# A change to a kernel

A Trainium2 kernel in raw Bass. Each change is traced through the code before it is run; then its result is given, and at the end why.

## The inputs

From the reference program:

~~~python
D_MODEL = 2048
BATCH = 1
SEQ = 512
DEPTH = 1
Q_BLOCK = 128
HEAD_WIDTH = 128
MLA_HEADS = (D_MODEL // 2) // HEAD_WIDTH
MLA_NOPE_DIM = 128
MLA_ROPE_DIM = 64
MLA_V_DIM = 128
MLA_QK_DIM = MLA_NOPE_DIM + MLA_ROPE_DIM
MLA_Q_RANK = 768
MLA_KV_RANK = 512
MLA_WIDTH = MLA_HEADS * MLA_V_DIM
FOX_HEADS = (D_MODEL // 2) // HEAD_WIDTH
FOX_HEAD_DIM = HEAD_WIDTH
FOX_WIDTH = FOX_HEADS * FOX_HEAD_DIM
D_MIX = MLA_WIDTH + FOX_WIDTH
ROPE_THETA = 10000.0
NORM_EPS = 1e-6
IN_SPLITS = (MLA_Q_RANK, MLA_KV_RANK, MLA_ROPE_DIM, MLA_WIDTH,
             FOX_WIDTH, FOX_WIDTH, FOX_WIDTH, FOX_HEADS, FOX_WIDTH)
D_IN = (MLA_Q_RANK + MLA_KV_RANK + MLA_ROPE_DIM + MLA_WIDTH
        + 4 * FOX_WIDTH + FOX_HEADS)
D_MIX_2 = D_MODEL
RMS_EPS = 1e-6
NEG_INF = -1e30
TINY = 1e-30
WIDTH_A = D_MIX_2 // 2
HEAD_DIM_A = 128
N_HEADS_A = WIDTH_A // HEAD_DIM_A
N_KV_A = 2
GROUP_A = N_HEADS_A // N_KV_A
KV_A = N_KV_A * HEAD_DIM_A
CMP_BLOCK = 32
CMP_STRIDE = 16
CMP_HIDDEN = 256
def setup_inputs(seed=0):
    out = dict(first_inputs(seed))
    for name, value in second_inputs(seed + 1).items():
        if name != "x":
            out[name + "_2"] = value
    return out
def setup_inputs(seed=0):
    import zlib
    import numpy as np
    out = dict(_drawn_inputs(seed))
    spreads = {}
    factors = {'g_q_latent': 8.0,
     'g_kv_latent': 7.053,
     'g_post': 4.019,
     'cmp_k_w1_2': 3.95,
     'cmp_k_w2_2': 3.97,
     'cmp_k_pos_2': 8.0,
     'cmp_v_pos_2': 6.965,
     'sinks_2': 27.795,
     'norm_g_2': 8.0,
     'final_g_2': 32.801}
    for name, (base, spread) in spreads.items():
        noise = np.random.default_rng([zlib.crc32(name.encode()), seed]).standard_normal(out[name].shape)
        drawn = base * np.exp(spread * noise) if base else spread * noise
        out[name] = __import__('jax').numpy.asarray(drawn.astype(out[name].dtype))
    for name, factor in factors.items():
        out[name] = (out[name] * factor).astype(out[name].dtype)
    return out
~~~

## The kernel

This version passes the check below. Parts that the changes do not touch are left out, as marked.

~~~python
import math
from contextlib import ExitStack
import concourse.bass as bass
from concourse import mybir
import numpy as np
F32 = mybir.dt.float32
F32R = mybir.dt.float32r
BF16 = mybir.dt.bfloat16
I32 = mybir.dt.int32
ALU = mybir.AluOpType
ACT = mybir.ActivationFunctionType
AX = mybir.AxisListType
S = 512
P = 128
NQ = S // P
D = 2048
KT = D // P
QR_T, KV_T = 6, 4
NHEAD = 8
NPAIR = 8
NCMP, JB = 31, 32
EPS = 1e-6
NEG = -1e30
# ... lines 24 to 29 stand in the diff
U_LAT = U_GATE + 12
# ... lines 31 to 37 stand in the diff
U_Q0 = U_GA + 2
U_W2 = U_Q0 + 2
U_A = U_W2 + 3
U_KVB = U_A + 4 * (NHEAD - 1)
U_B = U_KVB + 4
U_OUT2 = U_B + 4 * NPAIR
U_END = U_OUT2 + 32
# ... lines 45 to 48 left out
N_MLA = N_G6 + 2
N_OUT1 = N_MLA + 28
N_CMPIN = N_OUT1 + 16
# ... lines 52 to 63 left out
BANDED = 896
# ... lines 65 to 70 left out
TOKENS = (slice(0, 256), slice(256, 512))
# ... lines 72 to 75 left out
class At:
    def __init__(self, base, lap=0, per=0):
        self.base, self.lap, self.per = base, lap, per
    def __call__(self, more=0):
        return self.base + more + self.lap * self.per if self.per else self.base + more
    def on(self, more):
        return At(self.base + more, self.lap, self.per)
    def slot(self):
# ... lines 84 to 93 stand in the diff
        _build(nc, t, ctx)
def _build(nc, d, ctx):
    base = -(-nc.sbuf_base // 32) * 32
    arena = nc.sbuf_usable_end - base
    at = {"next": base}
    def place(name, shape, dtype=F32, offset=None):
        size = int(np.prod(shape[1:])) * (2 if dtype == BF16 else 4)
        if offset is None:
            offset = at["next"]
            at["next"] = offset + -(-size // 32) * 32
        at[name] = offset
        assert offset + size <= base + arena, (name, offset + size - base - arena)
        return nc.alloc_sbuf_tensor_at(name, shape, dtype, offset=offset)
    raw = [place(f"raw{s}", [P, 1024]) for s in range(SLOTS)]
    wh = [place(f"wh{s}", [P, 1024], F32R) for s in range(SLOTS)]
    wl = [place(f"wl{s}", [P, 1024], F32R) for s in range(SLOTS)]
    xh = place("xh", [P, KT, S], F32R)
    xl = place("xl", [P, KT, S], F32R)
    o = place("o", [P, KT, S])
    rb = place("rb", [P, S])
    y = place("y", [P, S])
    yv = place("yv", [P, S])
    e_t = place("e_t", [P, S])
    gate = place("gate", [P, S])
    prob = place("prob", [P, 2 * BANDED])
    pth = place("pth", [P, 2 * BANDED], F32R)
    ptl = place("ptl", [P, 2 * BANDED], F32R)
    ident = place("ident", [P, P])
    ones = place("ones", [P, P])
# ... lines 123 to 131 left out
    stage = at["next"]
    acc = place("acc", [P, S], offset=at["prob"])
# ... lines 134 to 136 left out
    def pair(name, shape, offset=None):
# ... lines 138 to 154 left out
    cum = place("cum", [NHEAD, S], offset=at["prob"] + 5120)
    lf = pair("lf", [P, NQ, NHEAD], offset=at["pth"])
    zf = place("zf", [P, 3, 32], offset=at["prob"])
    ang = [e_t, y, gate]
# ... lines 159 to 164 left out
    qr = [place("qr_a", [P, S], F32R), place("qr_b", [P, S], F32R)]
    cosq, sinq = place("cosq", [P, S]), place("sinq", [P, S])
    rkv = place("rkv", [P, S], offset=at["prob"] + 5120)
    rq = place("rq", [P, S], offset=at["gate"])
# ... lines 169 to 174 stand in the diff
    cos2 = place("cos2", [P, S])
    sin2 = place("sin2", [P, S])
    vcp = place("vcp", [96, 2, P], F32R)
    gat = place("gat", [P, NQ, 24])
    kv0 = at["next"]
    def group_kv(g, where):
        def both(name, shape, first, second):
            return place(name + "_h", shape, F32R, first), place(name + "_l", shape, F32R, second)
        end = where + 4352
        last = at["ptl"] + 5120 if g else end + 10240
        ksx = both(f"ks{g}", [P, 32 + S], where, where + 2176)
        return {"ksx": ksx, "kc": [part[:, 0:32] for part in ksx], "ks": [part[:, 32:32 + S] for part in ksx],
                "kw": both(f"kw{g}", [P, S], end, end + 2048),
                "vs": both(f"vs{g}", [P, NQ, P], end + 4096, end + 6144),
# ... lines 189 to 195 left out
    blk = place("blk", [P, JB // 2, 64], offset=kv0 + 16640)
# ... lines 197 to 205 left out
    oh = [place("oh0", [P, KT, 256], offset=kv0 + 4096), place("oh1", [P, KT, 256], offset=at["xh"])]
# ... lines 207 to 214 left out
        return cvec[:, cv[name][0] + j:cv[name][0] + j + w]
    def bank(name):
        return ctx.enter_context(nc.psum_tensor(name, [P, S], F32))
# ... lines 218 to 223 stand in the diff
    raw_full = [sem(f"raw_full{s}") for s in range(SLOTS)]
    w_hi, w_lo, w_used = sem("w_hi"), sem("w_lo"), sem("w_used")
    cvec_in, consts_in, x_in = sem("cvec_in"), sem("consts_in"), [sem(f"x_in{i}") for i in range(9)]
    pos_in, tri_in, tab2_in = sem("pos_in"), sem("tri_in"), sem("tab2_in")
    x_hi, x_lo, sq_done, sq_used = sem("x_hi"), sem("x_lo"), sem("sq_done"), sem("sq_used")
    acc_ready, sum_done, ms_done, rs_done, rb_done = (sem("acc_ready"), sem("sum_done"), sem("ms_done"),
                                                      sem("rs_done"), sem("rb_done"))
    y_done, ev_act, r_done = sem("y_done"), sem("ev_act"), sem("r_done")
    vt_done = sem("vt_done")
    s_done, nm_done, p_exp, p_norm = sem("s_done"), sem("nm_done"), sem("p_exp"), sem("p_norm")
    pn_tile, pn_head = sem("pn_tile"), sem("pn_head")
    inv_done, p_wide = sem("inv_done"), sem("p_wide")
    pt_done, pt_hi, pt_lo, pv_done, o_done = (sem("pt_done"), sem("pt_hi"), sem("pt_lo"), sem("pv_done"),
                                              sem("o_done"))
    sc_done, pc_exp, pc_norm, ptc_done, ptc_hi, ptc_lo = (sem("sc_done"), sem("pc_exp"), sem("pc_norm"),
                                                          sem("ptc_done"), sem("ptc_hi"), sem("ptc_lo"))
    red, tab, lfs, lft, cumd = sem("red"), sem("tab"), sem("lfs"), sem("lft"), sem("cumd")
    lat_act, cumh, cum_out = sem("lat_act"), sem("cumh"), sem("cum_out")
    bias_in, bias_masked = sem("bias_in"), sem("bias_masked")
    xn_in, xn_done, xn_out = sem("xn_in"), sem("xn_done"), sem("xn_out")
    xn_in2 = sem("xn_in2")
    xr1_in, xr1c_in, x_added = sem("xr1_in"), sem("xr1c_in"), [sem(f"x_added{i}") for i in range(4)]
    gad, hact, hdve, hpe, fin, stored = sem("gad"), sem("hact"), sem("hdve"), sem("hpe"), sem("fin"), sem("stored")
    blk_made, blk_hi, blk_lo, hid_turned = sem("blk_made"), sem("blk_hi"), sem("blk_lo"), sem("hid_turned")
    prescaled, fin_pool = sem("prescaled"), sem("fin_pool")
    kraw_in, kr_roped, kr_hi = sem("kraw_in"), sem("kr_roped"), sem("kr_hi")
# ... lines 250 to 255 stand in the diff
    four_done, raw_first, first_hi, first_lo = sem("four_done"), sem("raw_first"), sem("first_hi"), sem("first_lo")
    block = ctx.enter_context(nc.Block())
    @block.sync
    def _(sp):
        sp.dma_start(cvec[:, :n], d["cvec"]).then_inc(cvec_in, 16)
        def x_part(i):
            tiles = slice(X_PARTS[i], X_PARTS[i + 1])
            sp.dma_start(o[:, tiles, :], d["xt"][:, tiles, :]).then_inc(x_in[i], 16)
        def first_unit(u):
            sp.dma_start(raw[u % SLOTS][:, :], d["w"][u, :, :]).then_inc(raw_full[u % SLOTS], 16)
        sp.dma_start(raw[0][:, 0:512], d["w"][0, :, 0:512]).then_inc(raw_first, 16)
        x_part(0)
        sp.dma_start(raw[0][:, 512:1024], d["w"][0, :, 512:1024]).then_inc(raw_full[0], 16)
# ... lines 269 to 272 left out
        for i in range(5, 9):
            sp.wait_ge(w_lo, i - 4)
            x_part(i)
            first_unit(i - 1)
# ... lines 277 to 290 stand in the diff
                    sp.wait_ge(fin_pool, hf * POOL_TILES + j1)
                else:
                    sp.wait_ge(fin, hf * (KT - POOL_TILES) + j1 - POOL_TILES)
                sp.dma_start(d["out"][:, hf, j0:j1, :], oh[hf][:, j0:j1, :]).then_inc(stored, 16)
        sp.wait_ge(stored, 16 * 2 * len(STORES))
    @block.gpsimd
    def _(g):
# ... lines 298 to 302 left out
        for h in range(NHEAD):
# ... lines 304 to 309 left out
                    w = P * (t + 1)
                    g.dma_start(d["decay"][:, ROW[t]:ROW[t] + w], cum[:, 0:w]).then_inc(cum_out, 16)
                g.wait_ge(cum_out, 16 * NQ)
# ... lines 313 to 324 stand in the diff
            g.dma_start(d["xn"][:, k0:k0 + 4, :], o[:, k0:k0 + 4, :]).then_inc(xn_out, 16)
        for j in range(ADDED, KT):
            if j >= ADDED + 4:
                x_is_added(j - 4)
            g.wait_ge(scaled, j + 1 - ADDED)
            g.dma_start(o[:, j, :], d["xt"][:, j, :], accum_op=ALU.add).then_inc(x_added[j % 4], 16)
# ... lines 331 to 337 left out
        g.wait_ge(r_done, N_KVB)
        g.dma_start(cos2[:, :], d["cos_b"]).then_inc(tab2_in, 16)
        g.dma_start(sin2[:, :], d["sin_b"]).then_inc(tab2_in, 16)
        g.wait_ge(o_done, 32)
        for j in range(2):
            g.dma_start(xr2[j][:, :], d["xn"][:, j, :]).then_inc(xn_in if j == 0 else xn_in2, 16)
        with g.Fori(0, KT // 2 - 1) as i:
            for j in range(2):
                g.wait_ge(y_done, N_OUT2 + 1 + j + i * 2)
# ... lines 347 to 349 left out
        for hf in range(2):
            g.wait_ge(rb_done, 5 + hf)
            for j in range(POOL_TILES):
                g.tensor_tensor(oh[hf][:, j, :], o[:, j, TOKENS[hf]], rb[:, TOKENS[hf]], ALU.mult).then_inc(fin_pool, 1)
    def three(pe, out, ah, al, bh, bl, first, last, shared=False):
        pe.matmul(out, ah, bh, start=first, stop=False, skip_group_check=shared)
        pe.matmul(out, ah, bl, start=False, stop=False, skip_group_check=shared)
        return pe.matmul(out, al, bh, start=False, stop=last, skip_group_check=shared)
    def unit(pe, u, tiles, out, first, last, operand=(xh, xl), ready=None, free=None, used=True):
        s = u.slot()
        pe.wait_ge(w_lo, u(1))
        if free is not None:
            pe.wait_ge(y_done, free)
# ... lines 363 to 368 left out
        if used:
            ins.then_inc(w_used, 1)
    def half(pe, u, n_at, h, free, ready=None, into=None):
        unit(pe, u, [(i, 8 * h + i) for i in range(8)], (into or pj[n_at % 2])[:, :], h == 0, h == 1,
             ready=ready, free=free if h == 0 else None)
# ... lines 374 to 391 left out
    def pe_out(pe, a, vv, first=True, last=True, outs_done=None):
        if first and outs_done is not None:
            pe.wait_ge(o_done, outs_done)
# ... lines 395 to 401 left out
    def pe_turn_v(pe, strip, into=px, rests=1):
        pe.wait_ge(y_done, strip)
        pe.wait_ge(r_done, strip - rests)
# ... lines 405 to 407 left out
    def pe_together(pe, u, n_at, steps, count, order=NATURAL, strips=(0, 1)):
        for j in steps:
            pe.wait_ge(x_lo, count + j + 1)
            for s in strips:
                at_ = At(u + 2 * (j // 8) + s)
                if j % 8 == 0:
                    pe.wait_ge(w_lo, at_(1))
                if j == 0 and n_at + s >= 2:
                    pe.wait_ge(y_done, n_at + s - 1)
# ... lines 417 to 419 left out
                if j % 8 == 7:
                    ins.then_inc(w_used, 1)
    def pe_four(pe, u0, count, outs, summed, halved=False):
        for u in range(8):
            steps = [(2 * u + a, s) for a in range(2) for s in range(4)]
            slot = (u0 + u) % SLOTS
# ... lines 426 to 469 left out
    def pe_values(pe, u0, first):
        for u in range(8):
            slot = (u0 + u) % SLOTS
# ... lines 473 to 488 left out
            for i, (j, t) in enumerate(steps):
# ... lines 490 to 496 left out
                if first and j == KT - 1 and t == 0:
                    pe.wait_ge(consts_in, 16 * 5)
                    pe.wait_ge(sq_used, KT)
                    for t_ in range(NQ):
                        end = pe.matmul(px[:, t_:t_ + 1], acc[:, P * t_:P * t_ + P], ones[:, 0:1], start=t_ == 0,
# ... lines 502 to 529 left out
    def _(pe):
# ... lines 531 to 534 left out
        half(pe, At(8), 0, 0, None, into=po)
        pe_spread(pe, 0, (px,))
        half(pe, At(9), 0, 1, None, into=po)
# ... lines 538 to 562 left out
        def fox(h, last):
            u, n = lap(h), N_FOX + 3 * h + 3
            for s in range(8 if last else 6):
                if s == 0:
                    pe.wait_ge(r_done, n - 1)
# ... lines 568 to 616 left out
        def mla(p, u, n_, steps):
            a = A_MLA + 2 * p
            pe.wait_ge(r_done, n_(-3))
# ... lines 620 to 635 left out
            pe.wait_ge(r_done, n_(-1) if steps else n_(0))
# ... lines 637 to 649 left out
            else:
                pe_together(pe, U_OUT1, N_OUT1, range(11, 13), 2 * KT - 6, EARLY)
# ... lines 652 to 657 left out
        pe.wait_ge(y_done, n0(5))
        with pe.Fori(0, 3) as p:
            mla(p, At(U_MLA + 8, p, 8), At(N_MLA + 7, p, 7), True)
        mla(3, At(U_OUT1), At(N_OUT1), False)
        for steps, strips in ((range(13, 15), (0,)), (range(13, 15), (1,)), (range(15, KT), (0, 1))):
# ... lines 663 to 671 stand in the diff
        pe_spread(pe, 1, (po,))
        for i in range(WARM_MID):
            pe.matmul(px[:, :], ones[:, :], gate[:, :], start=True, stop=True)
        pe_four(pe, U_CMPIN, 3 * KT - 6, sb, summed=(4, 0))
        for s in range(8):
            half(pe, At(U_KV + s), N_KV + s // 2, s % 2, (N_KV - 4 if s < 4 else N_KV - 1 + s // 2))
        def turn_hidden(which):
# ... lines 679 to 682 left out
        def w1_unit(i):
# ... lines 684 to 687 left out
            pe.wait_ge(w_lo, u(1))
# ... lines 689 to 694 left out
            ins.then_inc(w_used, 1)
# ... lines 696 to 703 left out
        def gate_half(h):
            u = At(U_GA + h)
            pe.wait_ge(w_lo, u(1))
            if h == 0:
                pe.wait_ge(y_done, N_GA - 1)
# ... lines 709 to 715 left out
            ins.then_inc(w_used, 1)
# ... lines 717 to 725 left out
        pe.wait_ge(w_lo, u(1))
        pe.wait_ge(r_done, N_A)
# ... lines 728 to 732 left out
        ins.then_inc(w_used, 1)
# ... lines 734 to 739 left out
        def a_head(h, g_, u, n_):
            kv = kvg[g_]
            a = A_A + 2 * h
            pe.wait_ge(r_done, n_(-1))
# ... lines 744 to 891 left out
    def act_hi(a, u, cols=1024):
        s = u.slot()
        a.wait_ge(raw_full[s], (u.round() + 1) * 16)
        if u.per or u.base >= SLOTS:
            a.wait_ge(w_used, u(1 - SLOTS))
        a.activation(wh[s][:, :cols], raw[s][:, :cols], ACT.Copy).then_inc(w_hi, 1)
# ... lines 898 to 900 left out
    def act_part_v(a, turned, dst, src=px):
# ... lines 902 to 914 left out
        cols = slice(ROW[3], ROW[3] + S)
# ... lines 916 to 930 left out
    def _(a):
# ... lines 932 to 1010 left out
        def two_strips(u, evac, more=()):
            act_hi(a, u.on(2))
            act_hi(a, u.on(3))
            evac(0)
            act_hi(a, u.on(4))
            act_hi(a, u.on(5))
            for m in more:
                act_hi(a, u.on(m))
            evac(1)
# ... lines 1020 to 1047 left out
        a.wait_ge(w_used, U_G6 + 3)
        lat_hi(range(8))
        a.wait_ge(w_used, U_G6 + 4)
        lat_hi(range(8, QR_T + KV_T))
        act_gate(a, N_G6 + 1, y[:, :])
        def mla_evacs(n_, k_):
            if k_ in (2, 6):
                return
            if k_ == 3:
                a.wait_ge(y_done, n_(3) + 1)
                a.activation(qr[0][0:64, :], y[0:64, :], ACT.Copy)
                a.activation(qr[1][64:128, :], y[64:128, :], ACT.Copy).then_inc(ev_act, 1)
# ... lines 1060 to 1079 left out
        def out_hi(tiles):
            for j in tiles:
                a.activation(xh[:, j, :], o[:, j, :], ACT.Copy).then_inc(x_hi, 1)
        def mla(p, u, n_, steps):
# ... lines 1084 to 1086 left out
            else:
                a.wait_ge(w_used, U_OUT1)
                a.wait_ge(o_done, 12)
# ... lines 1090 to 1107 left out
            else:
                a.wait_ge(o_done, 14)
                out_hi(EARLY[8:10])
                a.wait_ge(o_done, 15)
# ... lines 1112 to 1128 left out
        with a.Fori(0, 3) as p:
            mla(p, At(U_MLA + 8, p, 8), At(N_MLA + 7, p, 7), True)
        mla(3, At(U_OUT1), At(N_OUT1), False)
        out_hi(EARLY[13:15])
        for j in range(2):
            act_hi(a, At(U_OUT1 + 4 + j))
        a.wait_ge(o_done, 16)
        out_hi(EARLY[15:])
        def out_square(n_, src):
# ... lines 1138 to 1156 stand in the diff
            if j < ADDED:
                a.wait_ge(xn_done, j + 1)
            else:
                a.wait_ge(x_added[j % 4], 16 * (j // 4 + (j % 4 >= ADDED)))
            a.activation(xh[:, j, :], o[:, j, :], ACT.Copy, scale=c("g_2", j)).then_inc(x_hi, 1)
            if j >= 2:
                a.wait_ge(sq_used, KT + j - 1)
            a.activation(sq[j % 2][:, :], o[:, j, :], ACT.Square).then_inc(sq_done, 1)
            if j in (5, 7, 9, 11):
                act_hi(a, At(U_CMPIN + (j + 3) // 2))
        act_hi(a, At(U_CMPIN + 8))
        act_rms(a, 4)
        act_hi(a, At(U_CMPIN + 9))
        def blocks_hi(i):
            a.wait_ge(blk_made, i + 1)
            a.activation(blkp[i // 2][:, 16 * (i % 2):16 * (i % 2) + 16, 0:64], blk[:, :, :], ACT.Copy).then_inc(blk_hi, 1)
# ... lines 1173 to 1191 left out
        def hidden_tanh(which):
            a.wait_ge(w_used, U_KVV + 12 * which + 12)
            a.activation(hsum[:, :], sb[which][64:128, 0:256], ACT.Copy).then_inc(low_out, 1)
# ... lines 1195 to 1213 left out
        a.activation(gat[:, :, :], px[:, :].rearrange("p (t d) -> p t d", t=NQ)[:, :, 0:24], ACT.Tanh,
                     scale=0.5).then_inc(ev_act, 1)
# ... lines 1216 to 1219 left out
        a.wait_ge(w_used, U_W2 + 1)
        a.activation(kvg[0]["kc"][0][:, :], px[:, 0:32], ACT.Copy)
        a.activation(kvg[1]["kc"][0][:, :], px[:, 32:64], ACT.Copy).then_inc(hact, 1)
        act_hi(a, At(U_W2 + 2))
        a.wait_ge(hpe, 1)
        a.activation(vcp[:, :, :], px[0:96, 0:256].rearrange("p (g d) -> p g d", g=2), ACT.Copy).then_inc(hact, 1)
        act_hi(a, At(U_A))
        act_hi(a, At(U_A + 1))
        def a_head(h, g_, u, n_, last):
# ... lines 1229 to 1240 left out
            a.activation(ptc[:, :], px[0:96, :], ACT.Copy).then_inc(ptc_hi, 1)
# ... lines 1242 to 1327 left out
    def lo(v_, u, cols=1024):
        s = u.slot()
        v_.wait_ge(w_hi, u(1))
        v_.tensor_tensor(wl[s][:, :cols], raw[s][:, :cols], wh[s][:, :cols].bitcast(F32), ALU.subtract)\
          .then_inc(w_lo, 1)
    def take(v_, n_, bank_, used, times, dst, done=w_used):
        v_.drain()
        v_.wait_ge(done, used)
        src = pj[bank_] if isinstance(bank_, int) else bank_
        v_.tensor_tensor(dst, src[:, :], times[:, :], ALU.mult).then_inc(y_done, 1)
    def take_rope(v_, bank_, used, cos_, sin_, half_, dst, rows=P, done=w_used):
        v_.drain()
        v_.wait_ge(done, used)
        src = pj[bank_] if isinstance(bank_, int) else bank_
# ... lines 1342 to 1354 left out
    def rest_v(v_, n_, pr, src=px):
# ... lines 1356 to 1362 left out
    def maxima(v_, i, scale, biased=False):
# ... lines 1364 to 1372 left out
    def divide(v_, i, times=None, tile_done=None, tiles=NQ):
        v_.drain()
        v_.wait_ge(p_exp, 4 * i + 4)
        ins = v_.reciprocal(rinv[:, 0:4], lsum[:, 0:4])
# ... lines 1377 to 1399 left out
    def o_at(reg):
        if isinstance(reg, int):
            return o[:, reg, :]
        return o[:, bass.ds(reg, 1), :].rearrange("p a n -> p (a n)")
# ... lines 1404 to 1416 left out
    def token_rms(v_, i, c0=0, c1=NQ):
# ... lines 1418 to 1433 left out
    def _(v_):
# ... lines 1435 to 1569 left out
        def two_strips(u, evac, more=()):
            lo(v_, u.on(2))
            lo(v_, u.on(3))
            evac(0, u(2))
            lo(v_, u.on(4))
            lo(v_, u.on(5))
            for m in more:
                lo(v_, u.on(m))
            evac(1, u(4))
# ... lines 1579 to 1600 left out
        for first, laps, into in ((0, 3, acc), (3, 1, sq[0])):
            with v_.Fori(first, first + laps) as i:
                def evac(j, used):
                    take(v_, None, (N_LAT + j) % 2, used, rb,
                         lat[:, bass.ds(i * 2 + j, 1), :].rearrange("p a n -> p (a n)"))
                    lat_evac(N_LAT + j + i * 2, into)
# ... lines 1607 to 1636 left out
        def mla_take(k_, used, first=False):
# ... lines 1638 to 1644 left out
        def rest_of(n_, k_):
            if k_ == 3:
                v_.drain()
                v_.wait_ge(ev_act, n_(3) + 1)
                v_.tensor_tensor(qr[0][64:128, :], y[0:64, :], qr[0][0:64, :].bitcast(F32), ALU.subtract)
                v_.tensor_tensor(qr[1][0:64, :], y[64:128, :], qr[1][64:128, :].bitcast(F32), ALU.subtract)\
                  .then_inc(r_done, 1)
# ... lines 1652 to 1682 left out
        def mla(p, u, n_, steps, first=False):
# ... lines 1684 to 1732 left out
            else:
# ... lines 1734 to 1736 left out
                v_.memset(acc[:, :], 0.0)
                for j in range(2):
                    lo(v_, At(U_OUT1 + 4 + j))
            head_out(v_, i + 1, o_at(p * 2 + 1), o_at(p * 2 + 1))
        mla(0, At(U_MLA + 8), At(N_MLA + 7), True, True)
        with v_.Fori(1, 3) as p:
            mla(p, At(U_MLA + 8, p, 8), At(N_MLA + 7, p, 7), True)
        mla(3, At(U_OUT1), At(N_OUT1), False)
        out_lo(range(15, KT))
        def add_square(n_):
# ... lines 1747 to 1774 stand in the diff
            if j >= ADDED:
                ins.then_inc(scaled, 1)
        def residual(j):
            v_.drain()
            v_.wait_ge(xr1_in if j < 2 else xr1c_in, 16)
            v_.tensor_tensor(o[:, j, :], o[:, j, :], xr1[:, j, :] if j < 2 else xr1c[:, 0, :], ALU.add)\
# ... lines 1781 to 1795 left out
        v_.tensor_tensor(acc[:, :], sq[0][:, :], sq[1][:, :], ALU.add).then_inc(sq_used, 2)
        scale_tile(5)
        scale_tile(6)
        new_rest(3)
        scale_tile(7)
        square_in(2, KT)
# ... lines 1802 to 1807 stand in the diff
            new_rest(j)
            square_in(j - 1, KT)
            if j in (6, 8, 10, 12):
                lo(v_, At(U_CMPIN + j // 2 + 1))
        square_in(KT - 1, KT)
        v_.drain().then_inc(acc_ready, 1)
        lo(v_, At(U_CMPIN + 8))
        rms_ms(v_, 4, D)
        rms_rb(v_, 4, rb)
        v_.wait_ge(tab2_in, 32)
        v_.tensor_tensor(cos2[:, :], cos2[:, :], rb[:, :], ALU.mult)
        v_.tensor_tensor(sin2[:, :], sin2[:, :], rb[:, :], ALU.mult)
        lo(v_, At(U_CMPIN + 9))
        def take_cmp(j):
            b = sb[j]
            used, done = (j + 1, four_done) if j < 3 else (U_CMPIN + 8, w_used)
# ... lines 1824 to 1827 left out
            v_.drain().then_inc(r_done, 1)
# ... lines 1829 to 1834 left out
        def blocks(i):
# ... lines 1836 to 1838 left out
            for g_ in range(2):
                src = cmp_in[i // 2][:, g_, :].rearrange("p (c j) -> p c j", j=16)
# ... lines 1841 to 1844 left out
        def blocks_lo(i):
# ... lines 1846 to 1848 left out
            v_.tensor_tensor(blkp[i // 2][:, half_, 64:128], blk[:, :, :], blkp[i // 2][:, half_, 0:64].bitcast(F32),
                             ALU.subtract).then_inc(blk_lo, 1)
# ... lines 1851 to 1859 left out
        v_.wait_ge(blk_zero, 1)
# ... lines 1861 to 1871 left out
        def hidden_lo(which):
            v_.drain()
            v_.wait_ge(hact, 2 * which + 2)
            v_.scalar_tensor_tensor(hidp[1][:, which, :, :], sb[2 + which][:, 0:P].rearrange("p (m c) -> p m c", m=2),
                                    0.5, hidp[0][:, which, :, :].bitcast(F32), ALU.mult, ALU.subtract).then_inc(hdve, 1)
        def hidden_sum(which):
            v_.wait_ge(low_out, which + 1)
            v_.tensor_tensor(hsum[:, :], hsum[:, :], sb[which][0:64, 0:256], ALU.add).then_inc(low_in, 1)
            v_.drain()
            v_.wait_ge(hact, 2 * which + 1)
            v_.scalar_tensor_tensor(hid[:, :], hide[:, :], 1.0, hsum[:, :], ALU.add, ALU.mult).then_inc(gad, 1)
        def lo_gate(h):
            s = (U_GA + h) % SLOTS
            v_.wait_ge(w_hi, U_GA + h + 1)
# ... lines 1886 to 1888 left out
            v_.tensor_copy(tiles[0][:, :, 32:56], tiles[1][:, :, 0:24].bitcast(F32)).then_inc(w_lo, 1)
# ... lines 1890 to 2083 left out
        last = NPAIR - 2
# ... lines 2085 to 2089 left out
        def out2(first, i, banks=(pj[N_OUT2 % 2], pj[1 - N_OUT2 % 2])):
            def evac(j, used):
                v_.drain()
                v_.wait_ge(xn_in if j == 0 else xn_in2, 16 * (first // 2 + 1) + i * 16)
                v_.wait_ge(w_used, used)
                v_.tensor_tensor(o_at(first + j + i * 2), banks[j][:, :], xr2[j][:, :], ALU.add)\
                  .then_inc(y_done, 1)
                add_square(N_OUT2 + 1 - 4 + first + j + i * 2)
# ... lines 2098 to 2105 left out
        def scale_out(hf):
            for j in range(POOL_TILES, KT):
                v_.scalar_tensor_tensor(oh[hf][:, j, :], o[:, j, TOKENS[hf]], c("g_fin", j),
                                        (po, sb[3])[hf][:, 0:256], ALU.mult, ALU.mult).then_inc(fin, 1)
        def last_evac(hf, j):
            v_.wait_ge(part_done, 2 * hf + j + 1)
            v_.tensor_tensor(o[:, 14 + j, TOKENS[hf]], last_bank[hf][j][:, 0:256], xr2[j][:, TOKENS[hf]], ALU.add)\
              .then_inc(y_done, 1)
        for hf in range(2):
# ... lines 2115 to 2118 left out
            v_.wait_ge(ev_act, N_OUT2 + KT - 4 - 1 + 2 * hf)
            v_.tensor_tensor(acc[:, TOKENS[hf]], acc[:, TOKENS[hf]], e_t[:, TOKENS[hf]], ALU.add)
            v_.drain().then_inc(acc_ready, 1)
# ... lines 2122 to 2130 left out
def kernel(**inputs):
# ... lines 2132 to 2137 left out
    units = []
# ... lines 2139 to 2203 left out
    both = [np.concatenate([64 * p + r(64), 64 * (p + 8) + r(64)]) for p in range(NPAIR)]
    for p in range(NPAIR):
        strip(w2, off[9] + both[p])
        strip(w2, off[12] + both[p])
# ... lines 2208 to 2215 stand in the diff
    sgn64 = np.where(part % 64 < 32, -1, 1).astype(f)
    sgn128 = np.where(part < 64, -1, 1).astype(f)
    tok = r(S).astype(f)
    ang_a = (tok[None, :] * inv128[part % 64][:, None]).astype(f)
# ... lines 2220 to 2256 left out
~~~

## The check

Each version is built for the chip and then run in the instruction-level simulator with its race detector on. The run must end, and the outputs must be finite and agree with the reference within bounds. A version can fail by a data race, a semaphore race, a deadlock, NaN or inf, wrong values, a read of memory that it has not written, or a refusal by the build. The simulator fills memory that was never written with NaN and refuses most reads of bytes that still belong to an earlier tile. The race detector takes semaphore waits and drains, with what follows from them, as order. Queue order serves between TensorE's matmuls and transposes, except in the row-tile case below; on another engine it does not order a compute instruction's write after an earlier compute instruction's read, whatever the distance. It also counts as data races, when nothing orders them, two engines on one PSUM bank and 32-partition quadrant, reads included; two matmuls from different row tiles of one tiling mode into one bank and quadrant; and two Pool instructions in which different Q7 cores both read or both write the same 16 partitions, the cores being counted from each operand's start partition. A wait on an engine's compute instruction covers its earlier compute instructions. Most reads of SBUF or PSUM bytes last written under another tensor's name are refused, padding included.

## Change 1, to the kernel above

~~~diff
--- before.py
+++ after.py
@@ -24,6 +24,8 @@
 LEAST = -3e38
 SLOTS = 4
 LEAD = 2
+PAIRS = 5
+FEWER = 4 * PAIRS
 U_MISC = 0
 U_FOX = 2
 U_GATE = U_FOX + 8 * NHEAD
@@ -31,7 +33,8 @@
 U_G6 = U_LAT + 20
 U_MLA = U_G6 + 4
 U_OUT1 = U_MLA + 32
-U_CMPIN = U_OUT1 + 32
+U_PAIRS = U_OUT1 + 12
+U_CMPIN = U_PAIRS + 8 * 5
 U_KV = U_CMPIN + 8
 U_KVV = U_KV + 8
 U_GA = U_KVV + 24
@@ -84,10 +87,14 @@
         assert self.per % SLOTS == 0
         return self.base % SLOTS
     def round(self):
-        r = self.base // SLOTS
+        r = (self.base - FEWER if self.base >= U_CMPIN else self.base) // SLOTS
         return r + self.lap * (self.per // SLOTS) if self.per else r
 def lap(h):
     return 16 + 6 * h + (8 if h > 3 else 0)
+def conv(q, i=0):
+    return U_PAIRS + 8 * q + i
+def pair_unit(q, m):
+    return U_PAIRS + 4 * q + m
 def build(nc, t):
     ctx = ExitStack()
     with ctx:
@@ -169,6 +176,16 @@
     qb = pair("qb", [P, S], offset=at["xh"] + 12 * 2048)
     kb = pair("kb", [P, S], offset=at["xh"] + 14 * 2048)
     vb = (place("vb_h", [P, NQ, P], F32R, at["pth"] + 5120), place("vb_l", [P, NQ, P], F32R, at["ptl"] + 5120))
+    chunks = [at["rb"] + 6144 * i for i in (0, 2, 3, 4)] + [stage + 6144 * i for i in range(4)]
+    th = [place(f"th{i}", [P, 3, 256], F32R, chunks[i]) for i in range(8)]
+    tl = [place(f"tl{i}", [P, 3, 256], F32R, chunks[i] + 3072) for i in range(8)]
+    tf = [place(f"tf{i}", [P, 3, 256], offset=chunks[i] + 3072) for i in range(8)]
+    wsum = place("wsum", [P, 1024], offset=stage + 24576)
+    p1 = place("p1", [P, 256], offset=at["gate"])
+    p16 = place("p16", [P, 256], offset=at["gate"] + 1024)
+    p15 = place("p15", [P, 256], offset=at["rb"] + 30720)
+    assert at["e_t"] == at["rb"] + 6144 and at["gate"] == at["rb"] + 8192 and at["prob"] == at["rb"] + 10240
+    assert at["ptl"] + 6144 == at["rb"] + 30720
     xr1 = place("xr1", [P, 2, S], offset=at["y"])
     xr1c = place("xr1c", [P, 1, S], offset=stage + 8192)
     at["next"] = stage
@@ -218,6 +235,9 @@
     sb = [bank(f"scores{i}") for i in range(4)]
     pj = [bank(f"strip{i}") for i in range(2)]
     po, px = bank("outputs"), bank("odds")
+    def pair_banks(q):
+        return (sb[0], sb[1], sb[2]) if q % 2 == 0 else (pj[N_OUT1 % 2], pj[1 - N_OUT1 % 2], po)
+    pair_from = (raw[2], wsum, raw[2], raw[3], raw[0], wsum, raw[1])
     last_bank = ((pj[N_OUT2 % 2], pj[1 - N_OUT2 % 2]), (sb[0], sb[1]))
     def sem(name):
         return ctx.enter_context(nc.semaphore(name))
@@ -250,6 +270,8 @@
     scaled, part_done = sem("scaled"), sem("part_done")
     low_out, low_in = sem("low_out"), sem("low_in")
     warm = sem("warm")
+    t_made, t_hi, t_lo, t4_hi, t4_lo = sem("t_made"), sem("t_hi"), sem("t_lo"), sem("t4_hi"), sem("t4_lo")
+    s_made, p1_out, w_part = sem("s_made"), sem("p1_out"), sem("w_part")
     blk_zero = sem("blk_zero")
     diag_done, spread = sem("diag_done"), sem("spread")
     vg_hi, vg_lo = sem("vg_hi"), sem("vg_lo")
@@ -277,14 +299,30 @@
             if i == 5:
                 for dst, name in ((ident, "ident"), (ones, "ones"), (mrow, "mrow"), (mwin, "mwin"), (maskc, "maskc")):
                     sp.dma_start(dst[:, :], d[name]).then_inc(consts_in, 16)
-        with sp.Fori(2, U_END // SLOTS) as r:
-            for s in range(SLOTS):
-                sp.wait_ge(w_lo, r * SLOTS + (s + 1 - SLOTS))
-                sp.dma_start(raw[s][:, :], d["w"][bass.ds(r * SLOTS + s, 1), :, :].rearrange("a p n -> p (a n)"))\
-                  .then_inc(raw_full[s], 16)
+        def loads(first, end, fewer):
+            with sp.Fori(first, end) as r:
+                for s in range(SLOTS):
+                    sp.wait_ge(w_lo, r * SLOTS + (s + 1 - SLOTS))
+                    sp.dma_start(raw[s][:, :],
+                                 d["w"][bass.ds(r * SLOTS + (s - fewer), 1), :, :].rearrange("a p n -> p (a n)"))\
+                      .then_inc(raw_full[s], 16)
+        def load(u, fewer):
+            sp.wait_ge(w_lo, u + 1 - SLOTS)
+            sp.dma_start(raw[u % SLOTS][:, :], d["w"][u - fewer, :, :]).then_inc(raw_full[u % SLOTS], 16)
+        loads(2, U_PAIRS // SLOTS, 0)
+        for u in range(U_PAIRS // SLOTS * SLOTS, U_PAIRS + SLOTS):
+            load(u, 0)
+        for q_ in range(1, PAIRS):
+            for m in range(4):
+                u = pair_unit(q_, m)
+                sp.wait_ge(w_lo, conv(q_ - 1, (4, 4, 5, 8)[m]))
+                sp.dma_start(raw[u % SLOTS][:, :], d["w"][u, :, :]).then_inc(raw_full[u % SLOTS], 16)
+        whole = -(-U_CMPIN // SLOTS)
+        for u in range(U_CMPIN, whole * SLOTS):
+            load(u, FEWER)
+        loads(whole, U_END // SLOTS, FEWER)
         for u in range(U_END // SLOTS * SLOTS, U_END):
-            sp.wait_ge(w_lo, u + 1 - SLOTS)
-            sp.dma_start(raw[u % SLOTS][:, :], d["w"][u, :, :]).then_inc(raw_full[u % SLOTS], 16)
+            load(u, FEWER)
         for hf in range(2):
             for j0, j1 in STORES:
                 if j0 < POOL_TILES:
@@ -313,12 +351,13 @@
             g.wait_ge(bias_in, 16 * (h + 1))
             g.dma_start(mfox[:, :], d["decay"][h:h + 1, :].to_broadcast((P, CAUSAL)), accum_op=ALU.add)\
              .then_inc(bias_masked, 16)
-        g.wait_ge(o_done, 16)
-        g.memset(blk[:, :, :], 0.0).then_inc(blk_zero, 1)
+        g.wait_ge(w_used, conv(PAIRS - 1, 5))
         g.dma_start(xr1[:, :, :], d["xt"][:, 0:2, :]).then_inc(xr1_in, 16)
         g.dma_start(xr1c[:, :, :], d["xt"][:, 2:3, :]).then_inc(xr1c_in, 16)
         g.dma_start(cos2[:, :], d["cos_a"]).then_inc(tab2_in, 16)
         g.dma_start(sin2[:, :], d["sin_a"]).then_inc(tab2_in, 16)
+        g.wait_ge(w_used, conv(PAIRS - 1, 6))
+        g.memset(blk[:, :, :], 0.0).then_inc(blk_zero, 1)
         def x_is_added(j):
             g.wait_ge(x_added[j % 4], 16 * (j // 4 + (j % 4 >= ADDED)))
         def xn_store(k0):
@@ -663,9 +702,37 @@
             pe_together(pe, U_OUT1, N_OUT1, steps, 2 * KT - 6, EARLY, strips)
         for s in range(4):
             half(pe, At(U_OUT1 + 4 + s), N_OUT1 + s // 2, s % 2, None, into=sb[s // 2])
-        with pe.Fori(1, KT // 2 - 1) as i:
-            for s in range(4):
-                half(pe, At(U_OUT1 + 4 + s, i, 4), N_OUT1 + s // 2, s % 2, N_OUT1 + 1 + s // 2 + i * 2)
+        for s in range(4):
+            half(pe, At(U_OUT1 + 8 + s), N_OUT1 + s // 2, s % 2, N_OUT1 + 1 + s // 2)
+        def product(q, i, out, first, bh, bl):
+            pe.wait_ge(w_lo, conv(q, 8 if i == 6 else i + 1))
+            slot = conv(q, i) % SLOTS
+            for k_ in range(8):
+                cols = slice(P * k_, P * k_ + P)
+                ins = three(pe, out[:, 0:256], wh[slot][:, cols], wl[slot][:, cols], bh(k_), bl(k_),
+                            first and k_ == 0, k_ == 7, True)
+            ins.then_inc(w_used, 2 if i == 6 else 1)
+        def of_x(first, tokens):
+            return lambda k_: xh[:, first + k_, tokens], lambda k_: xl[:, first + k_, tokens]
+        def of_t(j):
+            return lambda k_: th[k_][:, j, :], lambda k_: tl[k_][:, j, :]
+        for q_ in range(PAIRS):
+            bx, bz, by = pair_banks(q_)
+            pe.wait_ge(y_done, N_OUT1 + 2 * q_ + 4)
+            product(q_, 0, bx, True, *of_x(0, TOKENS[0]))
+            if q_ == 0:
+                pe.wait_ge(t_lo, 8)
+            product(q_, 1, bz, True, *of_t(0))
+            product(q_, 2, by, True, *of_t(1))
+            pe.wait_ge(p1_out, q_ + 1)
+            product(q_, 3, bx, False, *of_x(8, TOKENS[0]))
+            pe.wait_ge(w_part, 3 * q_ + 2)
+            product(q_, 4, by, False, *of_t(2))
+            product(q_, 5, bz, False, *of_x(8, TOKENS[1]))
+            pe.wait_ge(w_part, 3 * q_ + 3)
+            if q_ == 0:
+                pe.wait_ge(t4_lo, 2)
+            product(q_, 6, by, False, *of_x(0, TOKENS[1]))
         pe_token_sums(pe, 3, N_OUT1 + KT)
         for i in range(2):
             pe.matmul(sb[3][:, :], ones[:, :], rb[:, :], start=True, stop=True)
@@ -1138,19 +1205,80 @@
             a.wait_ge(y_done, n_ + 1)
             a.activation(e_t[:, :], src, ACT.Square).then_inc(ev_act, 1)
         a.activation(nms[:, 8:9], c("invf"), ACT.Sqrt)
-        for j in range(2):
+        def square_of(j):
             out_square(N_OUT1 + j, o[:, j, :])
-        with a.Fori(0, KT // 2 - 2) as i:
-            two_strips(At(U_OUT1 + 4, i, 4), lambda j: out_square(
-                N_OUT1 + 2 + j + i * 2, o[:, bass.ds(2 * i + 2 + j, 1), :].rearrange("p a n -> p (a n)")))
-        def last_square(j):
-            if j == 0:
-                out_square(N_OUT1 + KT - 2, o[:, KT - 2, :])
+        def t_tile(k_):
+            a.wait_ge(t_made, k_ + 1)
+            a.activation(th[k_][:, :, :], tf[k_][:, :, :], ACT.Copy).then_inc(t_hi, 1)
+        def plain_hi(m):
+            act_hi(a, At(U_OUT1 + m))
+        def pair_hi(q, i):
+            if q == PAIRS:
+                act_hi(a, At(U_CMPIN + i))
                 return
-            a.wait_ge(acc_ready, 3)
-            a.wait_ge(w_used, U_CMPIN)
-            a.activation(e_t[:, :], pj[1 - N_OUT1 % 2][:, :], ACT.Square).then_inc(ev_act, 1)
-        two_strips(At(U_CMPIN - 4), last_square, more=(6,))
+            if i in (0, 3, 6):
+                u = pair_unit(q, {0: 0, 3: 1, 6: 3}[i])
+                a.wait_ge(raw_full[u % SLOTS], (u // SLOTS + 1) * 16)
+            else:
+                a.wait_ge(s_made, 4 * q + {1: 1, 4: 2, 2: 3, 5: 4}[i])
+            a.wait_ge(w_used, conv(q, i - 3))
+            a.activation(wh[conv(q, i) % SLOTS][:, :], pair_from[i][:, :], ACT.Copy).then_inc(w_hi, 2 if i == 6 else 1)
+        def last_tile(b):
+            a.wait_ge(w_used, U_PAIRS)
+            a.activation(xh[:, 4 * b:4 * b + 4, TOKENS[1]], o[:, 8 + 4 * b:12 + 4 * b, TOKENS[0]], ACT.Copy)\
+             .then_inc(t4_hi, 1)
+        plain_hi(6)
+        t_tile(0)
+        square_of(0)
+        t_tile(1)
+        plain_hi(7)
+        square_of(1)
+        t_tile(2)
+        t_tile(3)
+        plain_hi(8)
+        square_of(2)
+        plain_hi(9)
+        t_tile(4)
+        t_tile(5)
+        square_of(3)
+        plain_hi(10)
+        plain_hi(11)
+        t_tile(6)
+        t_tile(7)
+        square_of(4)
+        for i in range(3):
+            pair_hi(0, i)
+        square_of(5)
+        for q_ in range(PAIRS):
+            bx, _, _ = pair_banks(q_)
+            j = 6 + 2 * q_
+            pair_hi(q_, 3)
+            if q_ == 0:
+                last_tile(0)
+            else:
+                square_of(j - 2)
+            a.wait_ge(w_used, conv(q_, 1))
+            a.wait_ge(y_done, N_OUT1 + j)
+            a.activation(p1[:, :], bx[:, 0:256], ACT.Copy).then_inc(p1_out, 1)
+            pair_hi(q_, 4)
+            if q_ == 0:
+                last_tile(1)
+            else:
+                a.wait_ge(r_done, N_OUT1 + j - 1)
+                square_of(j - 1)
+            pair_hi(q_, 5)
+            pair_hi(q_, 6)
+            a.wait_ge(w_used, conv(q_, 4))
+            a.activation(o[:, j, TOKENS[0]], bx[:, 0:256], ACT.Copy)
+            for i in range(3 if q_ < PAIRS - 1 else 2):
+                pair_hi(q_ + 1, i)
+        a.drain()
+        square_of(KT - 2)
+        a.wait_ge(r_done, N_OUT1 + KT - 1)
+        a.activation(e_t[:, TOKENS[1]], o[:, KT - 1, TOKENS[1]], ACT.Square)
+        a.wait_ge(y_done, N_OUT1 + KT)
+        a.activation(e_t[:, TOKENS[0]], o[:, KT - 1, TOKENS[0]], ACT.Square).then_inc(ev_act, 1)
+        act_hi(a, At(U_CMPIN + 2))
         act_root(a, 3)
         act_hi(a, At(U_CMPIN + 3))
         for j in range(KT):
@@ -1747,28 +1875,142 @@
             v_.drain()
             v_.wait_ge(ev_act, n_)
             v_.tensor_tensor(acc[:, :], acc[:, :], e_t[:, :], ALU.add).then_inc(r_done, 1)
-        def out1(first, i, last=False, banks=(pj[N_OUT1 % 2], pj[1 - N_OUT1 % 2])):
-            def evac(j, used):
-                v_.drain()
-                if last and j == 1:
-                    v_.wait_ge(ev_act, N_OUT1 + KT)
-                v_.wait_ge(w_used, used)
-                v_.tensor_copy(o_at(first + j + i * 2), banks[j][:, :]).then_inc(y_done, 1)
-                if last and j == 1:
-                    v_.drain().then_inc(r_done, 1)
-                else:
-                    add_square(N_OUT1 + 1 + first + j + i * 2)
-                if last and j == 0:
-                    v_.drain().then_inc(acc_ready, 1)
-            return evac
-        for j in range(2):
-            out1(0, 0)(j, U_OUT1 + 3 + j)
-        two_strips(At(U_OUT1 + 4), out1(2, 0, banks=sb[0:2]))
-        with v_.Fori(1, KT // 2 - 2) as i:
-            two_strips(At(U_OUT1 + 4, i, 4), out1(2, i))
-        two_strips(At(U_CMPIN - 4), out1(14, 0, True), more=(6,))
+        def out1(j):
+            src = sb[j - 2] if j in (2, 3) else pj[(N_OUT1 + j) % 2]
+            v_.drain()
+            v_.wait_ge(w_used, U_OUT1 + (3 + j if j < 2 else 2 + 2 * j))
+            v_.tensor_copy(o[:, j, :], src[:, :]).then_inc(y_done, 1)
+        def out1_square(j):
+            add_square(N_OUT1 + 1 + j)
+        def t_of(k_):
+            early, late = TOKENS
+            v_.tensor_tensor(tf[k_][:, 0, :], o[:, k_, late], o[:, k_, early], ALU.subtract)
+            v_.tensor_tensor(tf[k_][:, 2, :], o[:, 8 + k_, late], o[:, k_, late], ALU.subtract)
+            v_.drain()
+            v_.tensor_tensor(tf[k_][:, 1, :], o[:, 8 + k_, late], tf[k_][:, 0, :], ALU.subtract)
+            v_.drain()
+            v_.tensor_tensor(o[:, 8 + k_, early], o[:, 8 + k_, early], tf[k_][:, 1, :], ALU.subtract).then_inc(t_made, 1)
+        def t_rest(k_):
+            v_.wait_ge(t_hi, k_ + 1)
+            v_.tensor_tensor(tl[k_][:, :, :], tf[k_][:, :, :], th[k_][:, :, :].bitcast(F32), ALU.subtract)\
+              .then_inc(t_lo, 1)
+        def last_rest(b):
+            v_.wait_ge(t4_hi, b + 1)
+            hi = xh[:, 4 * b:4 * b + 4, TOKENS[1]]
+            v_.tensor_tensor(xl[:, 4 * b:4 * b + 4, TOKENS[1]], o[:, 8 + 4 * b:12 + 4 * b, TOKENS[0]], hi.bitcast(F32),
+                             ALU.subtract).then_inc(t4_lo, 1)
+        def plain_lo(m):
+            lo(v_, At(U_OUT1 + m))
+        def pair_lo(q, i):
+            if q == PAIRS:
+                lo(v_, At(U_CMPIN + i))
+                return
+            slot = conv(q, i) % SLOTS
+            v_.wait_ge(w_hi, conv(q, 8 if i == 6 else i + 1))
+            v_.tensor_tensor(wl[slot][:, :], pair_from[i][:, :], wh[slot][:, :].bitcast(F32), ALU.subtract)\
+              .then_inc(w_lo, 2 if i == 6 else 1)
+        def loaded(q, m):
+            u = pair_unit(q, m)
+            v_.wait_ge(raw_full[u % SLOTS], (u // SLOTS + 1) * 16)
+        def first_sums(q):
+            loaded(q, 2)
+            loaded(q, 3)
+            v_.tensor_tensor(wsum[:, :], raw[0][:, :], raw[1][:, :], ALU.add).then_inc(s_made, 1)
+            loaded(q, 0)
+            v_.tensor_tensor(raw[0][:, :], raw[2][:, :], raw[0][:, :], ALU.subtract).then_inc(s_made, 1)
+        def third_sum(q):
+            v_.drain()
+            v_.tensor_tensor(raw[2][:, :], wsum[:, :], raw[2][:, :], ALU.subtract).then_inc(s_made, 1)
+        def fourth_sum(q):
+            v_.drain()
+            loaded(q, 1)
+            v_.tensor_tensor(wsum[:, :], raw[3][:, :], raw[2][:, :], ALU.subtract).then_inc(s_made, 1)
+        t_of(0)
+        t_of(1)
+        out1(0)
+        plain_lo(6)
+        t_rest(0)
+        out1_square(0)
+        out1(1)
+        plain_lo(7)
+        t_rest(1)
+        out1_square(1)
+        t_of(2)
+        t_of(3)
+        t_rest(2)
+        plain_lo(8)
+        t_rest(3)
+        out1(2)
+        out1_square(2)
+        plain_lo(9)
+        t_of(4)
+        t_of(5)
+        t_rest(4)
+        out1(3)
+        out1_square(3)
+        t_rest(5)
+        plain_lo(10)
+        t_of(6)
+        plain_lo(11)
+        t_of(7)
+        t_rest(6)
+        out1(4)
+        out1_square(4)
+        t_rest(7)
+        pair_lo(0, 0)
+        first_sums(0)
+        pair_lo(0, 1)
+        third_sum(0)
+        pair_lo(0, 2)
+        fourth_sum(0)
+        out1(5)
+        out1_square(5)
+        for q_ in range(PAIRS):
+            bx, bz, by = pair_banks(q_)
+            j = 6 + 2 * q_
+            more = q_ < PAIRS - 1
+            pair_lo(q_, 3)
+            if q_ == 0:
+                last_rest(0)
+            pair_lo(q_, 4)
+            if q_ == 0:
+                last_rest(1)
+            else:
+                out1_square(j - 2)
+            v_.wait_ge(p1_out, q_ + 1)
+            v_.wait_ge(w_used, conv(q_, 2))
+            v_.tensor_tensor(p15[:, :], bz[:, 0:256], p1[:, :], ALU.add).then_inc(w_part, 1)
+            pair_lo(q_, 5)
+            if q_ > 0:
+                out1_square(j - 1)
+            v_.wait_ge(w_used, conv(q_, 3))
+            v_.tensor_tensor(p16[:, :], by[:, 0:256], p1[:, :], ALU.add).then_inc(w_part, 1)
+            pair_lo(q_, 6)
+            if more:
+                pair_lo(q_ + 1, 0)
+            v_.drain()
+            v_.wait_ge(w_used, conv(q_, 5))
+            v_.tensor_tensor(o[:, j + 1, TOKENS[1]], by[:, 0:256], p15[:, :], ALU.add).then_inc(w_part, 1)
+            if more:
+                first_sums(q_ + 1)
+                pair_lo(q_ + 1, 1)
+                third_sum(q_ + 1)
+            else:
+                pair_lo(q_ + 1, 0)
+            v_.wait_ge(w_used, conv(q_, 6))
+            v_.tensor_tensor(o[:, j, TOKENS[1]], bz[:, 0:256], p16[:, :], ALU.add).then_inc(y_done, 1)
+            if more:
+                pair_lo(q_ + 1, 2)
+                fourth_sum(q_ + 1)
+            else:
+                pair_lo(q_ + 1, 1)
+                out1_square(j)
+                v_.drain().then_inc(acc_ready, 1)
+            v_.wait_ge(w_used, conv(q_, 8))
+            v_.tensor_tensor(o[:, j + 1, TOKENS[0]], by[:, 0:256], p1[:, :], ALU.add).then_inc(y_done, 1)
+        v_.drain().then_inc(r_done, 1)
         token_rms(v_, 3)
-        lo(v_, At(U_CMPIN + 3))
+        lo(v_, At(U_CMPIN + 2))
         v_.wait_ge(spread, 2)
         def scale_tile(j):
             ins = v_.scalar_tensor_tensor(o[:, j, :], o[:, j, :], c("g_post", j), po[:, :], ALU.mult, ALU.mult)
@@ -1802,6 +2044,7 @@
         scale_tile(8)
         new_rest(4)
         square_in(3, KT)
+        lo(v_, At(U_CMPIN + 3))
         for j in range(5, KT):
             if j + 4 < KT:
                 scale_tile(j + 4)
@@ -2208,8 +2451,9 @@
     wo2 = np.concatenate([a["w_out_2"][0][:1024]] + [a["w_out_2"][0][1024 + b] for b in both], 0)
     for j in range(KT):
         strip(wo2, P * j + r(P))
-    units[U_OUT2 + 1], units[U_OUT2 + 2] = units[U_OUT2 + 2], units[U_OUT2 + 1]
-    assert len(units) == U_END
+    first = U_OUT2 - FEWER
+    units[first + 1], units[first + 2] = units[first + 2], units[first + 1]
+    assert len(units) == U_END - FEWER
     inv64 = (np.float32(10000.0) ** (-r(0, 64, 2).astype(f) / np.float32(64))).astype(f)
     inv128 = (np.float32(10000.0) ** (-r(0, 128, 2).astype(f) / np.float32(128))).astype(f)
     part = r(P)
~~~

### Trace

1. Hunks in order.
- Constants: `PAIRS` = 5, `FEWER` = 20, `U_PAIRS = U_OUT1 + 12`, `U_CMPIN = U_PAIRS + 40`.
- `At.round` subtracts 20 from bases at or above `U_CMPIN`. `conv` and `pair_unit` are new.
- SBUF: `th/tl/tf` over rb, y, yv, most of prob/pth/ptl, and stage; `wsum`; `p1`, `p16` over `gate`; `p15`.
- PSUM: `pair_banks` uses sb[0..2], or both pj banks with po. `pair_from` names the weight sources.
- Semaphores: t_made, t_hi, t_lo, t4_hi, t4_lo, s_made, p1_out, w_part.
- SP: the load loop is split.
- Pool: waits now on `w_used`; the blk memset moves.
- PE: strips 4 and 5 plain, then five pairs of seven products.
- ACT and DVE: the out1 evacuation, squares, weight splits and sums are rewritten; the CMPIN splits move.
- Host: unit count less 20.

2. Unit numbers. U_FOX=2, U_GATE=66, U_LAT=78, U_G6=98, U_MLA=102, U_OUT1=134, U_PAIRS=146, U_CMPIN=186. `conv(q,i)` slots for i=0..6 are 2,3,0,1,2,3,0. `pair_unit(q,m)` slots are 2,3,0,1. FEWER is a multiple of 4, so slots of later units hold. Unit 186 reads `d["w"]` row 166 = U_OUT1+32, the old U_CMPIN. Closed.

3. Load counts. Units 8..143 come from the loop, 144..149 from `load`, and 150..165 from pairs 1..4. Slot 2 has had 36 loads before unit 146, and the wait is (146//4+1)*16 = 37*16. Unit 186 waits (166//4+1)*16 = 42*16, and slot 2 has had 41 loads before it. Slot 0 for unit 188 waits 43*16, after unit 164 made 42. Closed, for the users of `round()`.

4. Are raw slots overwritten too soon? m=0 and m=1 wait `w_lo` at conv(q-1,4), that is `pair_lo(q-1,3)`. `fourth_sum(q-1)`, the last reader of raw[2], precedes it on DVE. m=2 waits conv 5, after `pair_lo` 4 has read raw[0]. m=3 waits conv 8, after `pair_lo` 6 has read raw[1]. Units 186 and 187 wait 183 and 184, and 188 waits 185, met by 186. Closed by `sp.wait_ge(w_lo, conv(q_ - 1, (4, 4, 5, 8)[m]))`.

5. Weight buffers. `pair_hi(q,i)` waits `w_used` at conv(q,i-3). For i=0 that is the end of product (q-1,4), slot 2; for i=2 it is conv(q-1,7), reached when product 6 adds two; for i=6 it is conv(q,3), the end of product 2, slot 0. `act_hi` of 186..189 waits 183..186, which frees slots 2,3,0,1. Closed.

6. Plain strips. Strip 4 waits y_done N_OUT1+1, the evacuation of strip 0 from the same pj bank; strip 5 waits N_OUT1+2. `out1(j)` waits w_used U_OUT1+3, 4, 6, 8, 10, 12. Closed.

7. Algebra. S1 = raw0+raw1, S3 = raw2-raw0, S2 = S1-raw2, S4 = raw3-S2. tf0 = T1, tf2 = T3, tf1 = B22-T1, and `o[:, 8+k, early]` becomes B21-T2 = -T4. bx = P1+P2; by = P6+P7-P4 after product 6; bz = P5+P3. p15 = P5+P1 and p16 = P6+P1. The outputs bx, bz+p16, by+p1 and by(before product 6)+p15 are the four Winograd results. Closed.

8. Do two engines meet in one PSUM bank? Product 3 writes bx after `p1_out`. Product 4 writes by after w_part 3q+2, which follows both p15 and p16. Product 5 writes bz after the same. Product 6 waits w_part 3q+3. Pair q+2 reuses the banks at y_done N_OUT1+2q+8, the count after pair q. ACT's last read of bx comes before its later `w_hi` increments, which `w_lo` carries to PE. Closed.

9. Overwrites of `o`. `t_of(k)` drains before writing `o[:, 8+k, early]`, and `out_lo` has waited on the high parts. Tile 8's -T4 is copied by `last_tile(0)` in pair 0, while o[:,8] is overwritten only in pair 1. `last_tile` writes late tokens of xh tiles 0..7 after `w_used >= U_PAIRS`; product 0 reads early tokens, and product 6 waits t4_lo 2. Closed.

10. Pool's loads. xr1 lies over y and yv, inside chunk 0. th and tl are last read by product 4, and Pool waits conv(4,5). blk is at kv0+16640 = stage+22144, so it reaches stage+26240 and meets `wsum` at stage+24576. wsum is last split for product 5, and Pool waits conv(4,6). Closed.

11. Every byte now shared, by name. The original order is rb at 0, y 2048, yv 4096, e_t 6144, gate 8192, prob 10240 (7168 bytes), pth 17408, ptl 24576, ident 31744. Chunks from rb are 0, 12288, 18432, 24576, each 6144 long. e_t and acc (10240..12288) stay clear, and p15 at 30720 ends at 31744. But `th[0]` is at `at["rb"]`, 3072 bytes, covering all 2048 bytes of rb. `p1` (8192..9216) and `p16` (9216..10240) cover all of gate. Does anything read rb or gate by name before each is rewritten?

12. ACT writes `th[0]` in `t_tile(0)`. After the last product PE runs `pe_token_sums(pe, 3, N_OUT1 + KT)` and then, at once, `pe.matmul(sb[3][:, :], ones[:, :], rb[:, :], start=True, stop=True)`, twice. This warming matmul reads all of rb. The next printed write under the name rb is `rms_rb(v_, 4, rb)`, after the whole scaling and square chain. The bodies of `pe_token_sums` and `token_rms` are left out. No write of rb is printed between `th[0]` and this read. Before the change nothing printed covered rb here; xr1 began at y. The bytes are therefore last written as th0 and read as rb, which the check refuses. That the result in sb[3] is discarded does not matter, since the operand is still read.

13. The second warming loop, `pe.matmul(px[:, :], ones[:, :], gate[:, :], ...)`, follows `pe_spread(pe, 1, (po,))`. Its bytes were written as p1 and p16 by pair 4, and no write under gate is printed between. It has the same fault if WARM_MID is above zero and no left-out line writes gate between; that constant is left out. It comes after the rb read.

14. Could a deadlock come before that? Pair 0: ACT splits 0, and DVE does `pair_lo(0,0)`, then `first_sums`, which needs units 148, 149, 146. Those loads wait w_lo 145, 146 and 143, all past. s_made for i=1,4,2,5 is 1,2,3,4, matching the order of issue. In a middle pair, q=2, `first_sums(2)` needs unit 157 (m=3), which waits w_lo conv(1,8), given by `pair_lo(1,6)` earlier on DVE. In pair 4, `last` tokens need w_used conv(4,8), and product 6 needs w_part 15, given just before. Nothing cycles.

15. Is an earlier race possible? p1 for pair q+1 is written after y_done N_OUT1+j, with j=8 for q+1=1, the count once pair 0's last read of p1 is done. tl written over tf is an in-place exact overlap after `t_hi`. Reads of y, yv and the stage tensors by the last MLA head lie in lines left out, so their order before `t_of` cannot be checked there.

16. Weighing. Scheduling, counts, banks and algebra all close. The certain fault on the printed lines is the warming read of rb after `th[0]` took its bytes, met right after the pairs; if WARM_MID is above zero and no left-out line writes gate between, the gate read would follow. The forecast is a refused read of another tensor's bytes.

Verdict before the run: it reads memory that it has not written, or goes out of bounds (chance of passing: 10 in 100).

### Result

The version read memory that it had not written, or went out of bounds.

~~~text
RuntimeError: Attempt to read data for sbuf tensor rb_64 (id: 21) accessed memory that's potentially conflicting with
  - th0_132 (line 113, 
~~~

## Trying a fix

Step 12 found this: the message's `rb_64` is the moving operand of the warming matmul into `sb[3]`, and `th0_132` is `th[0]`, placed by the change over rb. The rest of the message is cut. By step 13 the `gate` loop has the same slip if `WARM_MID` is above zero and no left-out line writes `gate` between. Both are given an operand whose bytes stay its own: `ones`.

~~~diff
--- before.py
+++ after.py
@@ -735,9 +735,9 @@
             product(q_, 6, by, False, *of_x(0, TOKENS[1]))
         pe_token_sums(pe, 3, N_OUT1 + KT)
-        for i in range(2):
-            pe.matmul(sb[3][:, :], ones[:, :], rb[:, :], start=True, stop=True)
+        for i in range(8):
+            pe.matmul(sb[3][:, 0:P], ones[:, :], ones[:, :], start=True, stop=True)
         pe_spread(pe, 1, (po,))
-        for i in range(WARM_MID):
-            pe.matmul(px[:, :], ones[:, :], gate[:, :], start=True, stop=True)
+        for i in range(4 * WARM_MID):
+            pe.matmul(px[:, 0:P], ones[:, :], ones[:, :], start=True, stop=True)
         pe_four(pe, U_CMPIN, 3 * KT - 6, sb, summed=(4, 0))
         for s in range(8):
~~~

`ones` has its own bytes and is only read here, so neither warming loop touches `th[0]`, `p1` or `p16` any more. Four times as many matmuls of 128 columns stream the same number of columns, into the same banks and at the same places, with no count changed. The remaining risk is a second fault behind the first: left-out lines may read another tensor under the new chunks, or values may drift past the bounds through the sums. Chance of passing: 77 in 100.

The patched version passed the check.

The first message names the `rb` read, and with both loops changed the check finds no fault; the patched version was not run on a chip. Neither loop reads overlaid bytes any more, and no order is added. The patch only meets the check's rule on names: the results of the old matmuls were, on the printed lines, discarded, so the kernel's outputs do not depend on it. It gives up two 512-column matmuls for eight of 128, now written only to columns `0:P`. "`gate` loop has the same slip" rests on the left-out `WARM_MID` and left-out lines.

## Why change 1 failed

The check refuses most reads of bytes last written under another tensor's name, even where the result is discarded. Before the change no printed placement in use at this point lay over `rb`: `xr1` starts at `y`, 2048 bytes above. No printed line reads this `sb[3]` result, so the matmuls likely only keep the array clock up. A chip would compute a discarded result from the stale bytes: only the checker objects (not run).

The trace in hindsight. The forecast was right, and steps 11 and 12 decided it.

Step 16's "the gate read would follow" is not shown by any run: the failing run stopped at `rb`, and the patched version no longer reads `gate` there. Whether that read would be refused depends on `WARM_MID`, which is left out, and on left-out lines that may write `gate` again. Steps 13 and 16 had kept the condition on `WARM_MID`.

Step 9 rests on the left-out body of `out_lo`, and step 15 left open the order of the last MLA head's reads; the pass settles both for the checker. The counts in steps 2 to 5, 8 and 14 recount correctly.

To carry over. When a change lays new tensors over an old buffer, list every later read under the old name, including matmuls whose result is discarded, and find, between the last overlay write and each read, a write under that name that covers the bytes read.
